# A change to a kernel

A Trainium2 kernel in Tile for eight cores. Each change is traced through the code before it is run; then its result is given, and at the end why.

## The inputs

From the reference program:

~~~python
D_MODEL = 1024
BATCH = 1
SEQ = 512
DEPTH = 2
N_META = 16
HG_HEADS = 8
HG_KDIM = 128
HG_VDIM = 128
HG_WIDTH = HG_HEADS * HG_VDIM
HG_QK_WIDTH = HG_HEADS * HG_KDIM
CHUNK = 16
AT_HEADS = 8
AT_HEAD_DIM = 64
AT_WIDTH = AT_HEADS * 2 * AT_HEAD_DIM
MIX_WIDTH = HG_WIDTH + AT_WIDTH
Q_BLOCK = 128
ROPE_THETA = 10000.0
NORM_EPS = 1e-6
F_FLOOR = 1e-30
IN_COLS = (HG_QK_WIDTH, HG_QK_WIDTH, HG_QK_WIDTH, HG_WIDTH, HG_WIDTH,
           AT_WIDTH, AT_WIDTH, AT_WIDTH, AT_WIDTH)
IN_WIDTH = 9216
kernel_name = "hymba_hgrn2_diffattn_encoder"
_drawn_inputs = setup_float32
def setup_float32(seed: int = 0) -> dict:
    key = jax.random.key(0)
    ks = jax.random.split(key, 10)
    f32 = jnp.float32
    return {
        "x": jax.random.normal(ks[0], (BATCH, SEQ, D_MODEL), f32),
        "meta_tokens": jax.random.normal(ks[1], (N_META, D_MODEL), f32),
        "norm_g": 1.0 + 0.02 * jax.random.normal(ks[2], (DEPTH, D_MODEL), f32),
        "w_in": jax.random.normal(ks[3], (DEPTH, D_MODEL, IN_WIDTH), f32) * D_MODEL ** -0.5,
        "hg_lb_logits": jax.random.normal(ks[4], (DEPTH, 2, HG_QK_WIDTH), f32),
        "hg_norm_g": 1.0 + 0.02 * jax.random.normal(ks[5], (DEPTH, HG_VDIM), f32),
        "diff_lambda": 0.1 * jax.random.normal(ks[6], (DEPTH, 4, AT_HEAD_DIM), f32),
        "diff_subln_g": 1.0 + 0.02 * jax.random.normal(ks[7], (DEPTH, 2 * AT_HEAD_DIM), f32),
        "w_out": jax.random.normal(ks[8], (DEPTH, MIX_WIDTH, D_MODEL), f32) * MIX_WIDTH ** -0.5,
        "final_norm_g": 1.0 + 0.02 * jax.random.normal(ks[9], (D_MODEL,), f32),
    }
def setup_float32(seed=0):
    import zlib
    import numpy as np
    out = dict(_drawn_inputs(seed))
    spreads = {}
    factors = {'hg_norm_g': 4.737, 'diff_subln_g': 6.23, 'final_norm_g': 2.855}
    for name, (base, spread) in spreads.items():
        noise = np.random.default_rng([zlib.crc32(name.encode()), seed]).standard_normal(out[name].shape)
        drawn = base * np.exp(spread * noise) if base else spread * noise
        out[name] = jnp.asarray(drawn.astype(out[name].dtype))
    for name, factor in factors.items():
        out[name] = (out[name] * factor).astype(out[name].dtype)
    return out
def setup_inputs():
    return {k: jnp.asarray(v).astype(jnp.bfloat16) for k, v in setup_float32(0).items()}
~~~

## The kernel

This version passes the check below.

~~~python
import math
import numpy as np
import ml_dtypes
from concourse import mybir
import concourse.bass as bass
from concourse.kernels.custom_comms import mesh
BF = mybir.dt.bfloat16
F32 = mybir.dt.float32
U8 = mybir.dt.uint8
I32 = mybir.dt.int32
ALU = mybir.AluOpType
ACTF = mybir.ActivationFunctionType
AX = mybir.AxisListType
GRP = [list(range(8))]
T = 528
NX = 512
PADT = 544
EPS = 1e-6
SLOTS = (1, 2, 0, 5, 6, 3, 7, 4, 8)
QT = [(j * 128, 128) for j in range(4)] + [(512, 16)]
LV = (1, 2, 4, 8, 16)
def input_shard_spec():
    return {}
def _tables():
    pos = np.concatenate([np.arange(16, 528), np.arange(16)]).astype(np.float32)
    inv = (10000.0 ** (-np.arange(0, 64, 2, dtype=np.float32) / 64)).astype(np.float32)
    ang = pos[None, :] * inv[:, None]
    c = np.tile(np.cos(ang), (4, 1)).astype(np.float32)
    s = np.tile(np.sin(ang), (4, 1)).astype(np.float32)
    cs = np.stack([c, s], axis=1)
    rot = np.zeros((128, 128), np.float32)
    for b in (0, 64):
        for i in range(32):
            rot[b + 32 + i, b + i] = -1.0
            rot[b + i, b + 32 + i] = 1.0
    ident = np.eye(128, dtype=np.float32)
    m4 = (np.arange(128)[:, None] % 32 == np.arange(128)[None, :] % 32).astype(np.float32)
    mats = np.stack([ident, rot, m4], axis=1).astype(ml_dtypes.bfloat16)
    masks = np.zeros((128, 6, 2, 160), np.uint8)
    s_ = np.arange(128)[:, None] % 32
    t_ = np.arange(160)[None, :] % 32
    for i, n in enumerate(LV):
        same = (s_ // (2 * n)) == (t_ // (2 * n))
        f = same & ((s_ // n) % 2 == 0) & ((t_ // n) % 2 == 1)
        b = same & ((s_ // n) % 2 == 1) & ((t_ // n) % 2 == 0)
        masks[:, i, 0] = f
        masks[:, i, 1] = b
    masks[:, 5, 0] = s_ == t_
    return cs, mats, masks
def kernel(tc, ins, outs):
    nc = tc.nc
    cs_np, mats_np, masks_np = _tables()
    cs_d = nc.inline_tensor(cs_np, name="cs_tab")
    mats_d = nc.inline_tensor(mats_np, name="mats_tab")
    masks_d = nc.inline_tensor(masks_np, name="masks_tab")
    pid = nc.sync.partition_id()
    from contextlib import ExitStack
    with ExitStack() as es:
        P = es.enter_context(tc.sbuf_pool(name="per", bufs=1))
        W2 = es.enter_context(tc.sbuf_pool(name="wk", bufs=2))
        PO = es.enter_context(tc.psum_pool(name="po", bufs=1))
        pp = {}
        PH = es.enter_context(tc.psum_pool(name="ph", bufs=1))
        PB = es.enter_context(tc.psum_pool(name="pb", bufs=2))
        def psum_phase(kind, tag):
            if pp:
                pp["es"].close()
            pe = pp["es"] = ExitStack()
            pa = pp["b"] = pe.enter_context(tc.psum_pool(name=f"p{kind}{tag}", bufs=2 if kind == "w" else 4))
            pp["ring"] = [PB, PB, PH] if kind == "w" else [PB] * 2 + [pa] * 4 + [PH]
            pp["i"] = 0
        es.callback(lambda: pp["es"].close())
        psum_phase("s", "i")
        def sm(shape=(128, 512), dt=F32):
            pool = pp["ring"][pp["i"] % len(pp["ring"])]
            pp["i"] += 1
            return pool.tile(list(shape), dt, name="sm")
        def sm_h():
            return PH.tile([128, 512], F32, name="sm")
        def lasting_only():
            pp["ring"] = [PB, PB, PH]
        def acc1():
            return PO.tile([128, 512], F32, name="o")
        dma = nc.sync.dma_start
        dma2 = nc.scalar.dma_start
        def log_tables():
            nc.scalar.preload_act_table_set("natural_log_exp_and_others")
        def tanh_tables():
            nc.scalar.preload_act_table_set("exp_and_others")
        es.enter_context(tc.manual_schedule(engines={mybir.EngineType.PE, mybir.EngineType.Activation}))
        log_tables()
        xn = P.tile([128, 4, 1024], BF, name="xn")
        xm = P.tile([16, 1024], BF, name="xm")
        mats = P.tile([128, 3, 128], BF, name="mats")
        vecs = P.tile([20, 128], BF, name="vecs")
        lbv = P.tile([4, 128], BF, name="lbv")
        xr = ins["x"][0].rearrange("(j p) d -> j p d", p=128)
        for j in range(4):
            dma(out=xn[:, j, :], in_=xr[j])
        dma2(out=mats[:], in_=mats_d[:, :, :])
        dma2(out=vecs[0:16, :], in_=ins["norm_g"][:, :].rearrange("l (k p) -> (l k) p", p=128))
        dma2(out=vecs[16:18, :], in_=ins["hg_norm_g"][:, :])
        dma2(out=vecs[18:20, :], in_=ins["diff_subln_g"][:, :])
        W = [[None] * 6 for _ in range(2)]
        masks = P.tile([128, 6, 2, 160], U8, name="masks")
        cst = P.tile([128, 2, T], F32, name="cst")
        def load_w(l):
            src = ins["w_in"][l].rearrange("(k p) c -> p k c", p=128)
            for g in range(5):
                w = P.tile([128, 8, 128], BF, name=f"w{l}_{g}")
                dma(out=w[:], in_=src[:, :, bass.ds(pid * 128 + SLOTS[g] * 1024, 128)])
                W[l][g] = w
                if l == 0 and g == 0:
                    dma(out=lbv[:], in_=ins["hg_lb_logits"][:, :, :].rearrange("l r c -> (l r) c")[:, bass.ds(pid * 128, 128)])
                    dma(out=xm[:], in_=ins["meta_tokens"][:, :])
                if l == 0 and g == 2:
                    dma(out=masks[:], in_=masks_d[:, :, :, :])
                if l == 0 and g == 3:
                    dma(out=cst[:], in_=cs_d[:, :, :])
            w = P.tile([128, 8, 4, 128], BF, name=f"w{l}_n")
            for g in range(4):
                dma(out=w[:, :, g, :], in_=src[:, :, bass.ds(pid * 128 + SLOTS[5 + g] * 1024, 128)])
            W[l][5] = w
        load_w(0)
        lamv = P.tile([128, 2, 4, 64], BF, name="lamv")
        dma(out=lamv[:].rearrange("p a b c -> p (a b c)"),
            in_=ins["diff_lambda"][:, :, :].rearrange("a b c -> (a b c)").unsqueeze(0).to_broadcast([128, 512]))
        xom = P.tile([16, 128], BF, name="xom")
        dma(out=xom[:], in_=ins["meta_tokens"][:, bass.ds(pid * 128, 128)])
        res0 = P.tile([128, 2, 256], BF, name="res0")
        for c in range(2):
            for g in range(4):
                dma(out=res0[32 * g:32 * g + 32, c, :], in_=ins["x"][0][bass.ds(pid * 32 + 256 * c, 32), 256 * g:256 * g + 256])
        wo = [None, None]
        def load_wo(l, gate=None):
            wo[l] = P.tile([128, 16, 1024], BF, name=f"wo{l}")
            src = ins["w_out"][l].rearrange("(k p) c -> p k c", p=128)
            for q in range(4):
                if gate is not None:
                    nc.gpsimd.tensor_copy(wo[l][0:1, 4 * q, 0:1], gate)
                dma(out=wo[l][:, 4 * q:4 * q + 4, :], in_=src[:, 4 * q:4 * q + 4, :])
        wo0c = P.tile([128, 16, 128], BF, name="wo0c")
        dma(out=wo0c[:], in_=ins["w_out"][0].rearrange("(k p) c -> p k c", p=128)[:, :, bass.ds(pid * 128, 128)])
        load_wo(0)
        load_w(1)
        gt = []
        for nm_, v in (("g1t", ins["norm_g"][1]), ("fgt", ins["final_norm_g"])):
            t = P.tile([128, 256], BF, name=nm_)
            for g in range(4):
                dma(out=t[32 * g:32 * g + 32, :], in_=v[256 * g:256 * g + 256].unsqueeze(0).to_broadcast([32, 256]))
            gt.append(t)
        ident = mats[:, 0, :]
        rot = mats[:, 1, :]
        halft = P.tile([128, 1], F32, name="half")
        nc.vector.memset(halft[:], 0.5)
        epst = P.tile([128, 1], F32, name="epst")
        nc.vector.memset(epst[:], EPS)
        def rsqrt(ss, nrow, ncol, denom, tag):
            y = P.tile([128, ncol], F32, name=f"ry{tag}")
            y = y[0:nrow, :]
            nc.scalar.activation(y, ss, ACTF.Ln, scale=1.0 / denom, bias=epst[0:nrow, :])
            nc.scalar.activation(y, y, ACTF.Exp, scale=-0.5)
            return y
        def newton_rsqrt(ss, nrow, ncol, denom, tag):
            v = P.tile([128, ncol], F32, name=f"nv{tag}")
            y = P.tile([128, ncol], F32, name=f"ny{tag}")
            a = P.tile([128, ncol], F32, name=f"na{tag}")
            it = P.tile([128, ncol], I32, name=f"ni{tag}")
            v, y, a, it = v[0:nrow, :], y[0:nrow, :], a[0:nrow, :], it[0:nrow, :]
            nc.vector.tensor_scalar(v, ss, 1.0 / denom, EPS, op0=ALU.mult, op1=ALU.add)
            nc.vector.tensor_scalar(it, v.bitcast(I32), 1, None, op0=ALU.logical_shift_right)
            nc.vector.tensor_scalar(y.bitcast(I32), it, -1, 0x5F3759DF, op0=ALU.mult, op1=ALU.add)
            for _ in range(2):
                nc.vector.scalar_tensor_tensor(a, y, -0.5, y, op0=ALU.mult, op1=ALU.mult)
                nc.vector.tensor_tensor(a, a, v, op=ALU.mult)
                nc.vector.scalar_tensor_tensor(y, a, 1.5, y, op0=ALU.add, op1=ALU.mult)
            return y
        zz = P.tile([128, 512], BF, name="zz")
        nc.gpsimd.memset(zz[:], 0.0)
        def fill(ps, n, cols=256):
            for _ in range(n):
                nc.tensor.matmul(ps[:, 0:cols], zz[:, 0:128], zz[:, 0:cols], start=True, stop=True)
        def warm(n, cols=512):
            fill(sm(), n, cols)
        warm(13)
        uxs = [None, None]
        def new_ux(c):
            return P.tile([128, 8, 256], BF, name=f"ux{c}")
        def new_um():
            return P.tile([128, 8, 16], BF, name="um")
        vt = P.tile([128, 20], F32, name="vt")
        vt_ps = sm((128, 1024), BF)
        nc.tensor.transpose(vt_ps[:, 0:20], vecs[:], ident[0:20, 0:20])
        nc.vector.tensor_copy(vt[:], vt_ps[:, 0:20])
        ssx = P.tile([128, 4], F32, name="ssx")
        Dx = P.tile([128, 4, 128], BF, name="Dx")
        rxs = [None, None]
        def xsq(j):
            jk = W2.tile([128, 1024], BF, name="jkx")
            if j != 1:
                nc.scalar.activation(jk[:], xn[:, j, :], ACTF.Square, accum_out=ssx[:, j:j + 1])
            else:
                nc.vector.scalar_tensor_tensor(jk[:], xn[:, j, :], 1.0, xn[:, j, :], op0=ALU.mult, op1=ALU.mult, accum_out=ssx[:, j:j + 1])
        def xrs(c):
            rx = rsqrt(ssx[:, 2 * c:2 * c + 2], 128, 2, 1024.0, f"x{c}")
            for j in (2 * c, 2 * c + 1):
                nc.vector.tensor_scalar(Dx[:, j, :], ident, rx[:, j % 2:j % 2 + 1], None, op0=ALU.mult)
        def xtr(c):
            uxs[c] = new_ux(c)
            for j in (2 * c, 2 * c + 1):
                sl = slice(128 * (j % 2), 128 * (j % 2) + 128)
                for h in range(2):
                    ps = sm()
                    for k in range(4):
                        nc.tensor.matmul(ps[:, 128 * k:128 * k + 128], xn[:, j, (4 * h + k) * 128:(4 * h + k) * 128 + 128], Dx[:, j, :], start=True, stop=True)
                    nv = 4 if h == 0 else 2
                    nc.vector.tensor_tensor(uxs[c][:, 4 * h:4 * h + nv, sl], ps[:, 0:128 * nv].rearrange("p (k t) -> p k t", k=nv),
                                            vt[:, 4 * h:4 * h + nv].unsqueeze(2).to_broadcast([128, nv, 128]), op=ALU.mult)
                    for k in range(nv, 4):
                        nc.scalar.activation(uxs[c][:, 4 * h + k, sl], ps[:, 128 * k:128 * k + 128], ACTF.Copy, scale=vt[:, 4 * h + k:4 * h + k + 1])
        xsq(0)
        xsq(1)
        xsq(2)
        xrs(0)
        xsq(3)
        xrs(1)
        xtr(0)
        tanh_tables()
        warm(2)
        xtr(1)
        jk = W2.tile([128, 1024], BF, name="jkx")
        ssm0 = P.tile([16, 1], F32, name="ssm0")
        nc.vector.scalar_tensor_tensor(jk[0:16, :], xm[:], 1.0, xm[:], op0=ALU.mult, op1=ALU.mult, accum_out=ssm0[:])
        rxm = newton_rsqrt(ssm0[:], 16, 1, 1024.0, "xm")
        Dm = P.tile([16, 16], BF, name="Dm")
        nc.vector.tensor_scalar(Dm[:], ident[0:16, 0:16], rxm, None, op0=ALU.mult)
        def meta_u(src, D, l):
            um_ = new_um()
            mps = sm()
            for k in range(8):
                nc.tensor.matmul(mps[:, 16 * k:16 * k + 16], src[:, k * 128:k * 128 + 128], D[:], start=True, stop=True)
            nc.vector.tensor_tensor(um_[:], mps[:, 0:128].rearrange("p (k t) -> p k t", k=8),
                                    vt[:, 8 * l:8 * l + 8].unsqueeze(2).to_broadcast([128, 8, 16]), op=ALU.mult)
            return um_
        lbd = P.tile([128, 2], F32, name="lbd")
        av = P.tile([128, 3, 2], F32, name="av")
        lam_init = [0.8 - 0.6 * math.exp(-0.3 * l) for l in range(2)]
        gains = P.tile([128, 2, 2], F32, name="gains")
        for l in range(2):
            nc.gpsimd.tensor_scalar(gains[:, l, 0:1], vt[:, 16 + l:17 + l], 0.5, None, op0=ALU.mult)
            nc.gpsimd.tensor_scalar(gains[:, l, 1:2], vt[:, 18 + l:19 + l], 0.5 * (1.0 - lam_init[l]), None, op0=ALU.mult)
        nlam = P.tile([128, 2], F32, name="nlam")
        ldot = P.tile([128, 4], F32, name="ldot")
        lprod = P.tile([128, 64], F32, name="lprod")
        lexp = P.tile([128, 2, 2], F32, name="lexp")
        m4f = P.tile([128, 128], F32, name="m4f")
        identf = P.tile([128, 128], F32, name="identf")
        h1 = P.tile([128, 2, 256], F32, name="h1")
        def late_setup():
            lb_ps = sm((128, 1024), BF)
            nc.tensor.transpose(lb_ps[:, 0:4], lbv[:], ident[0:4, 0:4])
            lbt = P.tile([128, 4], F32, name="lbt")
            nc.vector.tensor_copy(lbt[:], lb_ps[:, 0:4])
            nc.gpsimd.tensor_tensor(lbd[:], lbt[:, 2:4], lbt[:, 0:2], op=ALU.subtract)
            nc.scalar.activation(lbd[:], lbd[:], ACTF.Tanh, scale=0.5)
            nc.gpsimd.tensor_scalar(av[:, 0, :], lbd[:], -0.25, 0.25, op0=ALU.mult, op1=ALU.add)
            nc.gpsimd.tensor_scalar(av[:, 1, :], av[:, 0, :], -1.0, 1.0, op0=ALU.mult, op1=ALU.add)
            nc.gpsimd.tensor_scalar(av[:, 2, :], av[:, 0, :], -1.0, None, op0=ALU.mult)
            nc.gpsimd.tensor_copy(m4f[:], mats[:, 2, :])
            nc.gpsimd.tensor_copy(identf[:], ident)
            for l in range(2):
                for i in range(2):
                    nc.vector.scalar_tensor_tensor(lprod[:], lamv[:, l, 2 * i, :], 1.0, lamv[:, l, 2 * i + 1, :],
                                                   op0=ALU.mult, op1=ALU.mult, accum_out=ldot[:, 2 * l + i:2 * l + i + 1])
            nc.scalar.activation(lexp[:].rearrange("p a b -> p (a b)"), ldot[:], ACTF.Exp)
            nc.gpsimd.tensor_tensor(nlam[:], lexp[:, :, 1], lexp[:, :, 0], op=ALU.subtract)
            for l in range(2):
                nc.gpsimd.tensor_scalar(nlam[:, l:l + 1], nlam[:, l:l + 1], lam_init[l], None, op0=ALU.subtract)
        XP = P.tile([128, 2, PADT], BF, name="XP")
        XS = P.tile([128, 2, PADT], BF, name="XS")
        q0 = P.tile([128, PADT], BF, name="q0")
        for x in (XP, XS):
            nc.gpsimd.memset(x[:, :, T:PADT], 0.0)
        nc.gpsimd.memset(q0[:, T:PADT], 0.0)
        KF, QG = XS[:, 0, :], XS[:, 1, :]
        QF, KG = XP[:, 0, :], XP[:, 1, :]
        qks = {g: P.tile([128, PADT], BF, name=f"qr{g}") for g in (3, 4)}
        nc.gpsimd.memset(qks[3][:, T:PADT], 0.0)
        sos = [P.tile([128, 2, 5], F32, name=f"so{l}") for l in range(2)]
        for so_ in sos:
            nc.gpsimd.memset(so_[:], 1.0)
        SEG = ((0, 256), (256, T))
        SC = ((0, 1), (2, 3, 4))
        def cstart(c, g):
            return 128 * c + 32 * g if c < 4 else 512
        def layer(l, uxs, um):
            nq = 5 if l == 0 else 4
            def projT(g, s):
                ps = sm()
                for k in range(8):
                    nc.tensor.matmul(ps[:, 0:256], W[l][g][:, k, :], uxs[s][:, k, :], start=(k == 0), stop=(k == 7))
                if s == 1:
                    for k in range(8):
                        nc.tensor.matmul(ps[:, 256:272], W[l][g][:, k, :], um[0][:, k, :], start=(k == 0), stop=(k == 7))
                return ps
            Tt = P.tile([128, 2, T], F32, name="T1_")
            kdst = (XS[:, 0, :], XP[:, 1, :])
            def hg_gate(d, s):
                a0, a1 = SEG[s]
                n = a1 - a0
                ps = projT(d, s)
                th = W2.tile([128, 272], F32, name="th")
                nc.scalar.activation(th[:, 0:n], ps[:, 0:n], ACTF.Tanh, scale=0.5)
                if l == 0:
                    a, b, na = 0.5, 0.5, -0.5
                else:
                    a, b, na = (av[:, i, d:d + 1] for i in range(3))
                nc.scalar.activation(Tt[:, d, a0:a1], th[:, 0:n], ACTF.Identity, scale=a, bias=halft[:] if l == 0 else b)
                nc.vector.tensor_scalar(Tt[:, d, a0:a1], Tt[:, d, a0:a1], 1e-30, None, op0=ALU.max)
                nc.scalar.activation(kdst[d][:, a0:a1], th[:, 0:n], ACTF.Identity, scale=na, bias=halft[:] if l == 0 else a)
            def hg_q(s):
                a0, a1 = SEG[s]
                ps = projT(2, s)
                nc.scalar.copy(q0[:, a0:a1], ps[:, 0:a1 - a0])
                nc.vector.tensor_tensor(XP[:, 0, a0:a1], q0[:, a0:a1], Tt[:, 0, a0:a1], op=ALU.mult)
                nc.gpsimd.tensor_tensor(XS[:, 1, a0:a1], q0[:, a0:a1], Tt[:, 1, a0:a1], op=ALU.mult)
            hs = {}
            def update(s, n, Tc):
                a0 = SEG[s][0]
                L = (SEG[s][1] if n <= 8 else a0 + 256) - a0
                nb = L // n
                xb = XP[:, :, a0:a0 + L].rearrange("p a (b h n) -> p a b h n", h=2, n=n)[:, :, :, 1, :]
                xa = XS[:, :, a0:a0 + L].rearrange("p a (b h n) -> p a b h n", h=2, n=n)[:, :, :, 0, :]
                tv = Tc[:, :, 0:nb].rearrange("p a (b h) -> p a b h", h=2)
                shp = [128, 2, nb // 2, n]
                if n < 128:
                    nc.vector.tensor_tensor(xb, xb, tv[:, :, :, 0].unsqueeze(3).to_broadcast(shp), op=ALU.mult)
                    nc.gpsimd.tensor_tensor(xa, xa, tv[:, :, :, 1].unsqueeze(3).to_broadcast(shp), op=ALU.mult)
                else:
                    for d in range(2):
                        nc.vector.tensor_scalar(xb[:, d, 0, :], xb[:, d, 0, :], tv[:, d, 0, 0:1], None, op0=ALU.mult)
                        nc.vector.tensor_scalar(xa[:, d, 0, :], xa[:, d, 0, :], tv[:, d, 0, 1:2], None, op0=ALU.mult)
                Tn = P.tile([128, 2, nb // 2], F32, name=f"T{2 * n}_{s}")
                nc.vector.tensor_tensor(Tn[:], tv[:, :, :, 0], tv[:, :, :, 1], op=ALU.mult)
                return Tn
            def hg_levels(s):
                cs_ = SC[s]
                w = 32 * len(cs_)
                js = (2 * s, 2 * s + 1)
                Sc = P.tile([128, 2, w], BF, name=f"Sc{s}")
                nc.gpsimd.memset(Sc[:], 0.0)
                dg = sm()
                for ci, c in enumerate(cs_):
                    for d, k_ in enumerate((KF, KG)):
                        for g in range(4):
                            b = cstart(c, g)
                            nc.tensor.matmul(dg[32 * g:32 * g + 32, 32 * ci:32 * ci + 32], k_[:, b:b + 32], q0[:, b:b + 32],
                                             start=(d == 0), stop=(d == 1), tile_position=(0, 32 * g))
                nc.vector.copy_predicated(Sc[:, 0, :], masks[:, 5, 0, 0:w], dg[:, 0:w])
                Tc = Tt[:, :, SEG[s][0]:SEG[s][1]]
                for i, n in enumerate(LV):
                    pc = sm()
                    for d, (k_, q_) in enumerate(((KF, QF), (KG, QG))):
                        for ci, c in enumerate(cs_):
                            for g in range(4):
                                b = cstart(c, g)
                                o = w * d + 32 * ci
                                nc.tensor.matmul(pc[32 * g:32 * g + 32, o:o + 32], k_[:, b:b + 32], q_[:, b:b + 32],
                                                 start=True, stop=True, tile_position=(0, 32 * g))
                    Tn = update(s, n, Tc)
                    nc.vector.copy_predicated(Sc[:], masks[:, i, :, 0:w], pc[:, 0:2 * w].rearrange("p (a b) -> p a b", a=2))
                    Tc = Tn
                    yield
                o0 = 256 * s
                hs["Sd", s] = P.tile([128, 256], BF, name=f"Sds{s}")
                Sds = hs["Sd", s][:].rearrange("p (j t) -> p j t", j=2)
                for n in (32, 64):
                    Sd = sm()
                    for j in js:
                        for b in range(64 // n):
                            a0 = 2 * n * b
                            b0 = a0 + n
                            ca, cb = 128 * j + a0, 128 * j + b0
                            nc.tensor.matmul(Sd[a0:a0 + n, cb - o0:cb - o0 + n], KF[:, ca:ca + n], QF[:, cb:cb + n],
                                             start=True, stop=True, tile_position=(0, a0))
                            nc.tensor.matmul(Sd[b0:b0 + n, ca - o0:ca - o0 + n], KG[:, cb:cb + n], QG[:, ca:ca + n],
                                             start=True, stop=True, tile_position=(0, b0))
                    if n == 32:
                        for ji in range(2):
                            for d in range(2):
                                for g in range(4):
                                    o = Sd[32 * g:32 * g + 32, 128 * ji + 32 * g:128 * ji + 32 * g + 32]
                                    nc.tensor.matmul(o, ident[:, 32 * g:32 * g + 32], Sc[:, d, 32 * ji:32 * ji + 32],
                                                     start=(d == 0), stop=(d == 1), tile_position=(0, 32 * g))
                    Tc = update(s, n, Tc)
                    Sdr = Sd[:, 0:256].rearrange("p (j t) -> p j t", j=2)
                    for h in range(2):
                        c0 = 64 * (h if n == 32 else 1 - h)
                        nc.scalar.copy(Sds[64 * h:64 * h + 64, :, c0:c0 + 64], Sdr[64 * h:64 * h + 64, :, c0:c0 + 64])
                    yield
                if l == 0 and s == 1:
                    hs["mm"] = P.tile([16, 16], BF, name="Smm")
                    nc.gpsimd.tensor_tensor(hs["mm"][:], Sc[0:16, 0, 64:80], Sc[0:16, 1, 64:80], op=ALU.add)
                S1p = sm()
                for i in js:
                    j = i ^ 1
                    k_, q_ = (KF, QF) if i < j else (KG, QG)
                    nc.tensor.matmul(S1p[:, 128 * i - o0:128 * i - o0 + 128], k_[:, 128 * i:128 * i + 128], q_[:, 128 * j:128 * j + 128], start=True, stop=True)
                hs["T", s] = update(s, 128, Tc)
                hs["S1", s] = P.tile([128, 256], BF, name=f"S1s{s}")
                nc.scalar.copy(hs["S1", s][:], S1p[:, 0:256])
                yield
            def hg_cross():
                hs["S2"] = P.tile([128, 1024], BF, name="S2s")
                for hf in range(2):
                    S2p = sm()
                    for i in (2 * hf, 2 * hf + 1):
                        j0 = 2 if hf == 0 else 0
                        k_, q_ = (KF, QF) if hf == 0 else (KG, QG)
                        nc.tensor.matmul(S2p[:, 256 * (i % 2):256 * (i % 2) + 256], k_[:, 128 * i:128 * i + 128], q_[:, 128 * j0:128 * j0 + 256], start=True, stop=True)
                    (nc.scalar.copy if hf else nc.vector.tensor_copy)(hs["S2"][:, 512 * hf:512 * hf + 512], S2p[:])
                for d in range(2 if l == 0 else 1):
                    nc.vector.tensor_scalar(XP[:, d, 256:512], XP[:, d, 256:512], hs["T", 0][:, d, 0:1], None, op0=ALU.mult)
                yield
                Smf_p = sm()
                nc.tensor.matmul(Smf_p[0:16, :], KF[:, 512:528], QF[:, 0:512], start=True, stop=True)
                hs["mf"] = P.tile([16, 512], BF, name="Smf")
                nc.scalar.copy(hs["mf"][:], Smf_p[0:16, :])
                if l == 0:
                    Smb_p = sm()
                    for i in range(4):
                        nc.tensor.matmul(Smb_p[:, 16 * i:16 * i + 16], KG[:, 128 * i:128 * i + 128], QG[:, 512:528], start=True, stop=True)
                    hs["mb"] = P.tile([128, 64], BF, name="Smb")
                    nc.scalar.copy(hs["mb"][:], Smb_p[:, 0:64])
                yield
            qk = {g: qks[g] for g in (3, 4)}
            def rope_proj(g, s):
                a0, a1 = SEG[s]
                n = a1 - a0
                ps = projT(g, s)
                qc = W2.tile([128, 272], BF, name="qc")
                qs = W2.tile([128, 272], BF, name="qs")
                if g == 3 and s == 0:
                    qf = W2.tile([128, 272], F32, name="qf")
                    nc.scalar.copy(qf[:, 0:n], ps[:, 0:n])
                    src, eng = qf, nc.gpsimd
                else:
                    src, eng = ps, nc.vector
                eng.tensor_tensor(qc[:, 0:n], src[:, 0:n], cst[:, 0, a0:a1], op=ALU.mult)
                eng.tensor_tensor(qs[:, 0:n], src[:, 0:n], cst[:, 1, a0:a1], op=ALU.mult)
                return g, s, qc, qs
            def rope_mix(g, s, qc, qs):
                a0, a1 = SEG[s]
                n = a1 - a0
                pr = sm()
                nc.tensor.matmul(pr[:, 0:n], ident, qc[:, 0:n], start=True, stop=False)
                nc.tensor.matmul(pr[:, 0:n], rot, qs[:, 0:n], start=False, stop=True)
                nc.scalar.activation(qk[g][:, a0:a1], pr[:, 0:n], ACTF.Copy, scale=0.125 if g == 3 else 1.0)
            V = P.tile([128, 5, 2, 128], BF, name="V")
            G = P.tile([128, 5, 2, 128], BF, name="G")
            wn = W[l][5]
            def nat(j, part):
                ps = sm()
                for k in range(8):
                    nc.tensor.matmul(ps[:, 0:256], uxs[j // 2][:, k, 128 * (j % 2):128 * (j % 2) + 128], wn[:, k, 2 * part:2 * part + 2, :].rearrange("p a b -> p (a b)"),
                                     start=(k == 0), stop=(k == 7))
                src = ps[:, 0:256]
                if part == 0:
                    nc.scalar.copy(V[:, j, :, :].rearrange("p a b -> p (a b)"), src)
                else:
                    sg = W2.tile([128, 256], F32, name="sg")
                    nc.scalar.activation(sg[:], src, ACTF.Tanh, scale=0.5)
                    nc.vector.scalar_tensor_tensor(G[:, j, :, :].rearrange("p a b -> p (a b)"), sg[:], 1.0, src, op0=ALU.add, op1=ALU.mult)
            def nat_meta():
                ps = sm()
                gs = range(4) if l == 0 else range(2)
                for k in range(8):
                    for g in gs:
                        nc.tensor.matmul(ps[32 * g:32 * g + 16, 0:128], um[0][:, k, :], wn[:, k, g, :], start=(k == 0), stop=(k == 7), tile_position=(0, 32 * g))
                for g in range(2):
                    nc.scalar.copy(V[0:16, 4, g, :], ps[32 * g:32 * g + 16, 0:128])
                if l == 0:
                    for g in range(2):
                        src = ps[64 + 32 * g:80 + 32 * g, 0:128]
                        sg = W2.tile([128, 256], F32, name="sg")
                        nc.scalar.activation(sg[0:16, 0:128], src, ACTF.Tanh, scale=0.5)
                        nc.vector.scalar_tensor_tensor(G[0:16, 4, g, :], sg[0:16, 0:128], 1.0, src, op0=ALU.add, op1=ALU.mult)
            rp = {}
            lev = [None, None]
            def op_g0(s): hg_gate(0, s)
            def op_g1(s): hg_gate(1, s)
            def op_q(s):
                hg_q(s)
                lev[s] = hg_levels(s)
            def op_r3(s): rp[3, s] = rope_proj(3, s)
            def op_r4(s): rp[4, s] = rope_proj(4, s)
            def op_m3(s): rope_mix(*rp[3, s])
            def op_m4(s): rope_mix(*rp[4, s])
            def op_s(s): next(lev[s])
            def op_V(j): nat(j, 0)
            def op_G(j): nat(j, 1)
            def op_um(_): um.append(meta_u(xm, Dm, 0) if l == 0 else meta_u(umn[0], ident[0:16, 0:16], 1))
            def op_nm(_): nat_meta()
            def op_late(_): late_setup()
            hgx = hg_cross()
            def op_x(_): next(hgx)
            ops = dict(g0=op_g0, g1=op_g1, q=op_q, r3=op_r3, r4=op_r4, m3=op_m3, m4=op_m4, s=op_s, V=op_V, G=op_G, um=op_um, nm=op_nm,
                       late=op_late, x=op_x)
            if l == 0:
                plan = """g0:0 g1:0 q:0 r3:0 s:0 um:1 g0:1 s:0 g1:1 s:0 q:1 s:0 r4:0 s:1 s:0 r3:1 s:1 s:0 V:0 m3:0 r4:1 s:1 s:0 V:1 m4:0 s:1 s:0 G:0 m3:1 G:1 s:1
                    m4:1 late:0 s:1 G:2 b:0 s:1 nm:0 s:1 G:3"""
                plan2 = """S:4 e0:4 x:0 V:2 S:0 x:0 e0:0 e1:0 d:0 V:3 Tr:4 ev:4 S:1 ho:0 e0:1 e1:1 d:1 S:2 hq:0 PV:4 Tr:0 ev:0 e0:2 e1:2 d:2 w:2 Tr:1 ev:1 ho:1
                    PV:0 S:3 hq:1 om:0 PV:1 e0:3 e1:3 nw:0 d:3 fH:0 w:3 Tr:2 ev:2 log:0 PV:2 w:2 Tr:3 ev:3 tH:0 fA:0 mg:0 tA:0 PV:3 fB:0 mx:0 p0:0 pA:0"""
            else:
                plan = """g0:0 g1:0 q:0 r3:0 s:0 r4:0 s:0 m3:0 G:0 s:0 m4:0 G:1 s:0 V:0 s:0 V:1 s:0 s:0 s:0 um:1 g0:1 g1:1 q:1 r3:1
                    s:1 r4:1 s:1 wo:1 m3:1 G:2 s:1 m4:1 G:3 s:1 b:0 nm:0 s:1 V:2 s:1"""
                plan2 = """S:0 e0:0 e1:0 d:0 s:1 V:3 s:1 S:1 x:0 e0:1 e1:1 d:1 x:0 Tr:0 S:2 ev:0 ho:0 hq:0 ho:1 e0:2 e1:2 d:2 Tr:1 ev:1
                    PV:0 S:3 hq:1 PV:1 e0:3 e1:3 nw:0 d:3 fH:0 w:3 Tr:2 ev:2 log:0 PV:2 w:2 Tr:3 ev:3 tH:0 fA:0 tA:0 PV:3 fB:0 p0:0 pA:0"""
            ops["wo"] = lambda _: load_wo(1, um[0][0:1, 0, 0:1])
            def op_w(n):
                R["pre"] = sm()
                fill(R["pre"], n)
            ops["w"] = op_w
            ops["b"] = lambda _: lasting_only()
            ops["log"] = lambda _: log_tables()
            if l:
                psum_phase("s", f"a{l}")
            for i_, o in enumerate(plan.split()):
                nm_, v_ = o.split(":")
                ops[nm_](int(v_))
                if i_ == 0:
                    yield
            psum_phase("w", f"b{l}")
            qr, kr = qk[3], qk[4]
            so = sos[l]
            po = acc1()
            bigs = [pp["b"].tile([128, 1024], F32, name="big") for _ in range(2)]
            oas = {0: po[:, 0:256], 1: bigs[0][:, 768:1024]}
            R = {}
            OM = P.tile([16, 2, 128], F32, name="OM")
            at = {}
            def S(j):
                t0, n = QT[j]
                e = at[j] = {}
                if j == 4:
                    e["ps"] = bigs[0:1]
                    for c in range(2):
                        for a, b in ((0, 512), (512, 528)):
                            nc.tensor.matmul(bigs[0][32 * c:32 * c + 32, a:b], qr[64 * c:64 * c + 64, 512:544], kr[64 * c:64 * c + 64, a:b], start=True, stop=True,
                                             tile_position=(64 * c, 32 * c))
                    n = 64
                else:
                    e["ps"] = bigs
                    for c in range(2):
                        for a, b in ((0, 512), (512, 528)):
                            nc.tensor.matmul(bigs[c][0:n, a:b], qr[64 * c:64 * c + 64, t0:t0 + n], kr[64 * c:64 * c + 64, a:b], start=True, stop=True,
                                             tile_position=(64 * c, 0))
                e["n"] = n
                for nm_ in ("sums", "nm", "rr"):
                    e[nm_] = W2.tile([128, 2], F32, name=nm_)
                e["D"] = W2.tile([128, 2, 128], BF, name="D")
                e["P"] = [W2.tile([128, T], BF, name=f"p{c}") for c in range(len(e["ps"]))]
            def soft(j, c):
                e = at[j]
                n = e["n"]
                ps, nm, sums, rr, D = e["ps"][c], e["nm"], e["sums"], e["rr"], e["D"]
                nc.vector.reduce_max(nm[0:n, c:c + 1], ps[0:n, 0:T], axis=AX.X, negate=True)
                nc.scalar.activation(e["P"][c][0:n, :], ps[0:n, 0:T], ACTF.Exp, bias=nm[0:n, c:c + 1], accum_out=sums[0:n, c:c + 1])
                if j == 4:
                    nc.vector.reciprocal(rr[0:64, 0:1], sums[0:64, 0:1])
                    sel = mats[:, 2, 0:16]
                    nc.vector.tensor_scalar(D[0:32, 0, 0:16], sel[0:32, :], rr[0:32, 0:1], None, op0=ALU.mult)
                    nc.vector.tensor_scalar(D[32:64, 0, 0:16], sel[32:64, :], rr[32:64, 0:1], nlam[32:64, l:l + 1], op0=ALU.mult, op1=ALU.mult)
            def soft_d(j):
                e = at[j]
                sums, rr, D = e["sums"], e["rr"], e["D"]
                nc.vector.reciprocal(rr[:], sums[:])
                eng = nc.vector if j == 3 else nc.gpsimd
                eng.tensor_scalar(D[:, 0, :], ident, rr[:, 0:1], None, op0=ALU.mult)
                eng.tensor_scalar(D[:, 1, :], ident, rr[:, 1:2], nlam[:, l:l + 1], op0=ALU.mult, op1=ALU.mult)
            def Tr(j):
                e = at[j]
                n, pn, D = e["n"], QT[j][1], e["D"]
                nP = len(e["P"])
                ptp = e["ptp"] = R.pop("pre", None) or sm()
                for kt in range(4):
                    for c in range(nP):
                        nc.tensor.matmul(ptp[:, 128 * kt:128 * kt + pn], e["P"][c][0:n, 128 * kt:128 * kt + 128], D[0:n, c, 0:pn], start=(c == 0), stop=(c == nP - 1))
                ptp2 = e["ptp2"] = po[:, 384:512]
                for c in range(nP):
                    nc.tensor.matmul(ptp2[0:16, 0:pn], e["P"][c][0:n, 512:528], D[0:n, c, 0:pn], start=(c == 0), stop=(c == nP - 1))
            def ev(j):
                e = at[j]
                pn = QT[j][1]
                src = e["ptp"][:].rearrange("p (a b) -> p a b", a=4)
                pts = e["pts"] = P.tile([128, 4, 128], BF, name=f"pts{j % 3}")
                nc.vector.tensor_copy(pts[:, 0:3, 0:pn], src[:, 0:3, 0:pn])
                nc.scalar.copy(pts[:, 3, 0:pn], src[:, 3, 0:pn])
                pts2 = e["pts2"] = P.tile([16, 128], BF, name=f"pts2{j % 3}")
                nc.scalar.copy(pts2[:, 0:pn], e["ptp2"][0:16, 0:pn])
            def PV(j):
                e = at[j]
                pn = QT[j][1]
                i = 0 if j == 4 else j // 2
                o = oas[i][:, 128 * (j % 2):128 * (j % 2) + 128] if j < 4 else po[0:16, 256:384]
                for kt in range(4):
                    nc.tensor.matmul(o, e["pts"][:, kt, 0:pn], V[:, kt, 1, :], start=(kt == 0), stop=False)
                nc.tensor.matmul(o, e["pts2"][:, 0:pn], V[0:16, 4, 1, :], start=False, stop=True)
                if j == 4:
                    nc.scalar.copy(OM[:, 1, :], o)
                sq_acc(o, pn, 1, j)
            def sq_acc(o, n, half, j):
                jk = W2.tile([128, 128], BF, name="jk")
                nc.scalar.activation(jk[0:n, :], o, ACTF.Square, accum_out=so[0:n, half, j:j + 1])
            def hg_out(h):
                oh = R["oh"]
                for j in (2 * h, 2 * h + 1):
                    o = oh[:, 128 * j:128 * j + 128]
                    s, jj = j // 2, j % 2
                    nc.tensor.matmul(o, hs["Sd", s][:, 128 * jj:128 * jj + 128], V[:, j, 0, :], start=True, stop=False)
                    nc.tensor.matmul(o, hs["S1", s][:, 128 * (1 - jj):128 * (1 - jj) + 128], V[:, j ^ 1, 0, :], start=False, stop=False)
                    for i in ((2, 3) if j < 2 else (0, 1)):
                        nc.tensor.matmul(o, hs["S2"][:, 256 * i + 128 * jj:256 * i + 128 * jj + 128], V[:, i, 0, :], start=False, stop=False)
                    nc.tensor.matmul(o, hs["mf"][:, 128 * j:128 * j + 128], V[0:16, 4, 0, :], start=False, stop=True)
            def hg_meta():
                om = bigs[1][0:16, 640:768]
                for i in range(4):
                    nc.tensor.matmul(om, hs["mb"][:, 16 * i:16 * i + 16], V[:, i, 0, :], start=(i == 0), stop=False)
                nc.tensor.matmul(om, hs["mm"][:], V[0:16, 4, 0, :], start=False, stop=True)
                nc.scalar.copy(OM[:, 0, :], om)
                sq_acc(om, 16, 0, 4)
            def hg_sq(h):
                for j in (2 * h, 2 * h + 1):
                    sq_acc(R["oh"][:, 128 * j:128 * j + 128], 128, 0, j)
            def finish(O, half, js, name):
                if name == "B":
                    y = rsqrt(so[:, half, js[0]:js[-1] + 1], 128, len(js), 128.0, f"o{name}")
                else:
                    y = R["y"][:, 5 * half + js[0]:5 * half + js[-1] + 1]
                M = P.tile([128, len(js), 128], BF, name=f"M{name}")
                for i, j in enumerate(js):
                    nc.vector.scalar_tensor_tensor(M[:, i, :], O[:, 128 * i:128 * i + 128], y[:, i:i + 1], G[:, j, half, :], op0=ALU.mult, op1=ALU.mult)
                def rest():
                    tp = sm((128, 1024), BF)
                    for i in range(len(js)):
                        nc.tensor.transpose(tp[:, 128 * i:128 * i + 128], M[:, i, :], ident)
                    nh = len(js) // 2
                    mx = P.tile([128, 8, nh, 32], BF, name=f"mx{name}")
                    nc.scalar.activation(mx[:].rearrange("p r h t -> p h r t"),
                                         tp[:, 0:256 * nh].rearrange("p (h r t) -> p h r t", h=nh, r=8), ACTF.Copy, scale=gains[:, l, half:half + 1])
                    r = P.tile([128, 8, 32 * nh], BF, name=f"r{name}")
                    mesh.tile_mesh_alltoall_device(tc, r[:], mx[:].rearrange("p r h t -> p r (h t)"), replica_groups=GRP)
                    return r
                return rest
            def meta_gate():
                y = R["y"][0:16, :]
                Mm = P.tile([16, 2, 128], BF, name="Mm")
                for half in range(2):
                    nc.vector.scalar_tensor_tensor(Mm[:, half, :], OM[:, half, :], y[:, 5 * half + 4:5 * half + 5], G[0:16, 4, half, :], op0=ALU.mult, op1=ALU.mult)
                return Mm
            def meta_mix(Mm):
                tpm = sm((128, 1024), BF)
                for half in range(2):
                    nc.tensor.transpose(tpm[:, 16 * half:16 * half + 16], Mm[:, half, :], ident[0:16, 0:16])
                mxm = P.tile([128, 2, 16], BF, name="mxm")
                nc.vector.tensor_tensor(mxm[:], tpm[:, 0:32].rearrange("p (a b) -> p a b", a=2),
                                        gains[:, l, :].unsqueeze(2).to_broadcast([128, 2, 16]), op=ALU.mult)
                evm = P.tile([128, 8, 32], BF, name="evm")
                mesh.tile_mesh_allgather_device(tc, evm[:], mxm[:].rearrange("p a b -> p (a b)"), "R p f -> S p R f", replica_groups=GRP)
                return evm
            def out_start(c):
                pf = bigs[1][:, 0:256] if c else sm_h()
                if l == 0:
                    nc.tensor.matmul(pf[:, 0:256], ident, res0[:, c, :], start=True, stop=False)
                else:
                    nc.tensor.matmul(pf[:, 0:256], identf[:], h1[:, c, :], start=True, stop=False)
                return pf
            def out_half(pf, ev, half, c):
                for r in range(8):
                    for g in range(4):
                        nc.tensor.matmul(pf[32 * g:32 * g + 32, 0:256], ev[:, r, 32 * c:32 * c + 32], wo[l][:, 8 * half + r, 256 * g:256 * g + 256],
                                         start=False, stop=(half == 1 and r == 7), tile_position=(0, 32 * g))
            ops["S"] = S
            ops["e0"] = lambda j: soft(j, 0)
            ops["e1"] = lambda j: soft(j, 1)
            ops["d"] = soft_d
            ops["Tr"], ops["ev"], ops["PV"] = Tr, ev, PV
            def op_ho(h):
                if h == 0:
                    R["oh"] = sm_h()
                    pp["ring"] = [PB]
                    fill(R["oh"], 4)
                hg_out(h)
            def op_hq(h): hg_sq(h)
            def op_nw(_): R["y"] = newton_rsqrt(so[:].rearrange("p a b -> p (a b)"), 128, 10, 128.0, "so")
            def op_om(_): hg_meta()
            def op_fA(_): R["fA"] = finish(oas[0], 1, (0, 1), "A")
            def op_fB(_): R["fB"] = finish(oas[1], 1, (2, 3), "B")
            def op_fH(_): R["fH"] = finish(R["oh"], 0, (0, 1, 2, 3), "H")
            def op_mg(_): R["Mm"] = meta_gate()
            def op_mx(_): R["evm"] = meta_mix(R["Mm"])
            def op_t(x):
                def f(_): R["r" + x] = R["f" + x]()
                return f
            def op_p0(_):
                R["pf0"] = out_start(0)
                out_half(R["pf0"], R["rH"], 0, 0)
            def op_pA(_): out_half(R["pf0"], R["rA"], 1, 0)
            ops.update(p0=op_p0, pA=op_pA, ho=op_ho, hq=op_hq, nw=op_nw, om=op_om, mg=op_mg, mx=op_mx, fA=op_fA, fB=op_fB, fH=op_fH, tA=op_t("A"), tB=op_t("B"), tH=op_t("H"),)
            for o in plan2.split():
                nm_, v_ = o.split(":")
                ops[nm_](int(v_))
            R.update(start=out_start, outp=out_half, tB=R["fB"])
            yield R
        umn = []
        def meta_out(evm):
            pm = sm()
            for i in range(16):
                half, r = i // 8, i % 8
                nc.tensor.matmul(pm[0:16, 0:128], evm[:, r, 16 * half:16 * half + 16], wo0c[:, i, :], start=(i == 0), stop=(i == 15))
            hm = P.tile([16, 128], F32, name="hm")
            nc.vector.tensor_tensor(hm[:], pm[0:16, 0:128], xom[:], op=ALU.add)
            hma = P.tile([16, 8, 128], F32, name="hma")
            mesh.tile_mesh_allgather_device(tc, hma[:], hm[:], "R p f -> S p R f", replica_groups=GRP)
            hmf = hma[:].rearrange("p a b -> p (a b)")
            jk = W2.tile([128, 1024], BF, name="jkx")
            ssm = P.tile([16, 1], F32, name="ssm")
            nc.vector.scalar_tensor_tensor(jk[0:16, :], hmf, 1.0, hmf, op0=ALU.mult, op1=ALU.mult, accum_out=ssm[:])
            ym = newton_rsqrt(ssm[:], 16, 1, 1024.0, "m")
            umn.append(P.tile([16, 1024], BF, name="umn"))
            nc.vector.tensor_scalar(umn[0][:], hmf, ym, None, op0=ALU.mult)
        def n_sq(pf, tag):
            jk = W2.tile([128, 256], BF, name="jkf")
            fs = P.tile([128, 1], F32, name=f"fs{tag}")
            nc.scalar.activation(jk[:], pf[:, 0:256], ACTF.Square, accum_out=fs[:])
            return fs
        def n_sum(fs):
            fps = sm()
            nc.tensor.matmul(fps[:, 0:1], m4f[:], fs[:], start=True, stop=True)
            return fps
        def n_scale(pf, fps, gtile, tag):
            fr = rsqrt(fps[:, 0:1], 128, 1, 1024.0, f"f{tag}")
            ob = P.tile([128, 256], BF, name=f"ob{tag}")
            nc.vector.scalar_tensor_tensor(ob[:], pf[:, 0:256], fr, gtile[:], op0=ALU.mult, op1=ALU.mult)
            return ob
        def gather_u(c, pf, ob):
            nc.vector.tensor_copy(h1[:, c, :], pf[:, 0:256])
            tp = sm((128, 1024), BF)
            for b in range(2):
                nc.tensor.transpose(tp[:, 128 * b:128 * b + 128], ob[:, 128 * b:128 * b + 128], ident)
            us = P.tile([128, 8, 32], BF, name=f"us{c}")
            nc.scalar.copy(us[:].rearrange("p (g b) t -> p b g t", b=2), tp[:, 0:256].rearrange("p (b g t) -> p b g t", b=2, g=4))
            uxs1[c] = new_ux(c)
            mesh.tile_mesh_allgather_device(tc, uxs1[c][:], us[:], "R p k t -> S p k (R t)", replica_groups=GRP)
        oev = P.tile([128, 2, 8, 256], BF, name="xn")
        def emit(c, pf, ob):
            mesh.tile_mesh_allgather_device(tc, oev[:, c, :, :], ob[:], "R p f -> S p R f", replica_groups=GRP)
            orr = outs[0][0][256 * c:256 * c + 256, :].rearrange("(r t) c -> t r c", r=8)
            for g in range(4):
                (dma2 if g % 2 and c else dma)(out=orr[:, :, 256 * g:256 * g + 256], in_=oev[32 * g:32 * g + 32, c, :, :])
        def finish_layer(l, lay, use, nxt):
            R = next(lay)
            pf0 = R["pf0"]
            fs0 = n_sq(pf0, "0")
            rB = R["tB"]()
            fps0 = n_sum(fs0)
            ob0 = n_scale(pf0, fps0, gt[l], "0")
            pf1 = R["start"](1)
            R["outp"](pf1, R["rH"], 0, 1)
            use(0, pf0, ob0)
            R["outp"](pf1, rB, 1, 0)
            fs1 = n_sq(pf1, "1")
            fps1 = n_sum(fs1)
            if l == 0:
                meta_out(R["evm"])
            ob1 = n_scale(pf1, fps1, gt[l], "1")
            use(1, pf1, ob1)
            nxt()
        uxs1 = [None, None]
        lay0 = layer(0, uxs, [])
        next(lay0)
        lay1 = layer(1, uxs1, [])
        def begin1():
            tanh_tables()
            next(lay1)
        finish_layer(0, lay0, gather_u, begin1)
        finish_layer(1, lay1, emit, lambda: None)
~~~

## The check

Each version is built for the chip and then run in the instruction-level simulator with its race detector on. The run must end, and the outputs must be finite and agree with the reference within bounds. A version can fail by a data race, a semaphore race, a deadlock, NaN or inf, wrong values, a read of memory that it has not written, or a refusal by the build. The simulator fills memory that was never written with NaN and refuses most reads of bytes that still belong to an earlier tile. Tile gives a tile its slot at its first write; tiles of one tag take their slots in the order in which the code first writes them, while other ready work may be reordered; a deadlock over slots is found when the kernel is built. The race detector takes semaphore waits and drains, with what follows from them, as order. Queue order serves between TensorE's matmuls and transposes, except in the row-tile case below; on another engine it does not order a compute instruction's write after an earlier compute instruction's read, whatever the distance. It also counts as data races, when nothing orders them, two engines on one PSUM bank and 32-partition quadrant, reads included; two matmuls from different row tiles of one tiling mode into one bank and quadrant; and two Pool instructions in which different Q7 cores both read or both write the same 16 partitions, the cores being counted from each operand's start partition. A wait on an engine's compute instruction covers its earlier compute instructions. Most reads of SBUF or PSUM bytes last written under another tensor's name are refused, padding included.

## Change 1, to the kernel above

~~~diff
--- before.py
+++ after.py
@@ -508,20 +508,21 @@
                        late=op_late, x=op_x)
             if l == 0:
                 plan = """g0:0 g1:0 q:0 r3:0 s:0 um:1 g0:1 s:0 g1:1 s:0 q:1 s:0 r4:0 s:1 s:0 r3:1 s:1 s:0 V:0 m3:0 r4:1 s:1 s:0 V:1 m4:0 s:1 s:0 G:0 m3:1 G:1 s:1
-                    m4:1 late:0 s:1 G:2 b:0 s:1 nm:0 s:1 G:3"""
-                plan2 = """S:4 e0:4 x:0 V:2 S:0 x:0 e0:0 e1:0 d:0 V:3 Tr:4 ev:4 S:1 ho:0 e0:1 e1:1 d:1 S:2 hq:0 PV:4 Tr:0 ev:0 e0:2 e1:2 d:2 w:2 Tr:1 ev:1 ho:1
-                    PV:0 S:3 hq:1 om:0 PV:1 e0:3 e1:3 nw:0 d:3 fH:0 w:3 Tr:2 ev:2 log:0 PV:2 w:2 Tr:3 ev:3 tH:0 fA:0 mg:0 tA:0 PV:3 fB:0 mx:0 p0:0 pA:0"""
+                    m4:1 late:0"""
+                plan2 = """S:4 s:1 e0:4 G:2 S:0 s:1 e0:0 e1:0 nm:0 d:0 V:2 s:1 Tr:4 ev:4 S:1 V:3 x:0 e0:1 e1:1 d:1 x:0 G:3 Tr:0 ev:0 S:2 ho:0 hq:0 ho:1
+                    PV:4 e0:2 e1:2 d:2 Tr:1 ev:1 PV:0 S:3 hq:1 om:0 PV:1 e0:3 e1:3 nw:0 d:3 w:3 Tr:2 ev:2 log:0 PV:2 w:2 Tr:3 ev:3 fH:0 PV:3 tH:0 fB:0 fA:0 w:4 tA:0
+                    p0:0 tB:0 pA:0 mg:0 mx:0"""
             else:
                 plan = """g0:0 g1:0 q:0 r3:0 s:0 r4:0 s:0 m3:0 G:0 s:0 m4:0 G:1 s:0 V:0 s:0 V:1 s:0 s:0 s:0 um:1 g0:1 g1:1 q:1 r3:1
-                    s:1 r4:1 s:1 wo:1 m3:1 G:2 s:1 m4:1 G:3 s:1 b:0 nm:0 s:1 V:2 s:1"""
-                plan2 = """S:0 e0:0 e1:0 d:0 s:1 V:3 s:1 S:1 x:0 e0:1 e1:1 d:1 x:0 Tr:0 S:2 ev:0 ho:0 hq:0 ho:1 e0:2 e1:2 d:2 Tr:1 ev:1
-                    PV:0 S:3 hq:1 PV:1 e0:3 e1:3 nw:0 d:3 fH:0 w:3 Tr:2 ev:2 log:0 PV:2 w:2 Tr:3 ev:3 tH:0 fA:0 tA:0 PV:3 fB:0 p0:0 pA:0"""
+                    s:1 r4:1 s:1 wo:1 m3:1 s:1 m4:1"""
+                plan2 = """S:0 s:1 e0:0 e1:0 G:2 s:1 d:0 nm:0 S:1 s:1 G:3 e0:1 e1:1 d:1 V:2 s:1 Tr:0 ev:0 V:3 s:1 S:2 x:0 e0:2 e1:2 d:2 x:0 Tr:1 ev:1 PV:0
+                    ho:0 ho:1 S:3 hq:0 hq:1 PV:1 e0:3 e1:3 nw:0 d:3 w:3 Tr:2 ev:2 log:0 PV:2 w:2 Tr:3 ev:3 fH:0 PV:3 tH:0 fB:0 fA:0 w:4 tA:0 p0:0 tB:0 pA:0"""
+            ops["b"] = lambda _: lasting_only()
             ops["wo"] = lambda _: load_wo(1, um[0][0:1, 0, 0:1])
             def op_w(n):
                 R["pre"] = sm()
                 fill(R["pre"], n)
             ops["w"] = op_w
-            ops["b"] = lambda _: lasting_only()
             ops["log"] = lambda _: log_tables()
             if l:
                 psum_phase("s", f"a{l}")
@@ -641,7 +642,7 @@
                 for i, j in enumerate(js):
                     nc.vector.scalar_tensor_tensor(M[:, i, :], O[:, 128 * i:128 * i + 128], y[:, i:i + 1], G[:, j, half, :], op0=ALU.mult, op1=ALU.mult)
                 def rest():
-                    tp = sm((128, 1024), BF)
+                    tp = (R.pop("pre", None) or sm())[:].bitcast(BF)
                     for i in range(len(js)):
                         nc.tensor.transpose(tp[:, 128 * i:128 * i + 128], M[:, i, :], ident)
                     nh = len(js) // 2
@@ -710,7 +711,7 @@
             for o in plan2.split():
                 nm_, v_ = o.split(":")
                 ops[nm_](int(v_))
-            R.update(start=out_start, outp=out_half, tB=R["fB"])
+            R.update(start=out_start, outp=out_half)
             yield R
         umn = []
         def meta_out(evm):
@@ -762,7 +763,7 @@
             R = next(lay)
             pf0 = R["pf0"]
             fs0 = n_sq(pf0, "0")
-            rB = R["tB"]()
+            rB = R["rB"]
             fps0 = n_sum(fs0)
             ob0 = n_scale(pf0, fps0, gt[l], "0")
             pf1 = R["start"](1)
~~~

### Trace

**Step 1. The hunks in order.**
- Plan strings, layer 0: `b:0` is dropped, and the last three `s:1` plus `G:2`, `nm:0`, `G:3` move into `plan2`. `fH` moves after `ev:3`, `PV:4` after `ho:1`, `mg`/`mx` to the end. `w:4` and `tB:0` are new. Touches PB, PH, `bigs`, `po`.
- Plan strings, layer 1: five `s:1` plus `G:2`, `G:3`, `nm:0`, `V:2` move into `plan2`.
- `ops["b"]`: moved up, no longer called.
- `rest()`: `tp` becomes `(R.pop("pre", None) or sm())[:].bitcast(BF)`.
- `R.update` loses `tB`. `finish_layer` reads `R["rB"]`.

**Step 2. Generator counts.** `hg_levels` yields 5 (LV) + 2 (32, 64) + 1 = 8 times; a ninth `next` raises.
- Layer 0 `s:0`: 8 in plan. Layer 0 `s:1`: after `r4:0`, `r3:1`, `r4:1`, `m4:0`, `G:1` = 5, then after `S:4`, `S:0`, `V:2` = 8.
- Layer 1 `s:0`: 8. `s:1`: after `r3:1`, `r4:1`, `m3:1` = 3, then after `S:0`, `G:2`, `S:1`, `V:2`, `V:3` = 8.
- `hg_cross` yields twice, and `x:0` appears twice in each layer, always after the eighth `s:1`. So `hs["T", 0]` and all level updates precede the rescaling of `XP[:, d, 256:512]`. No StopIteration, no reordered update.

**Step 3. Are the inputs of the moved work ready?** Layer 0 `ho:0` reads `hs["Sd"]`, `hs["S1"]`, `hs["S2"]`, `hs["mf"]`, V 0..3 and `V[0:16, 4, 0]`. Before it stand V:0, V:1, V:2, V:3, `nm:0` and both `x`. `om:0` reads `hs["mm"]`, written in the eighth `s:1`, and `hs["mb"]`, written in the second `x`. `e0:4` needs `nlam`, from `late:0` at the end of plan. Layer 1: `V:3 s:1 S:2 x:0 ... x:0 Tr:1 ev:1 PV:0 ho:0`, all present. `PV:0` reads V 0..3 and meta V; `V:3` and `nm:0` are ahead. G:2, G:3 precede `fH`/`fB`. `S(j)` needs m3/m4 of both segments: the last is `m4:1` at plan's end.

**Step 4. Does dropping `b:0` break the phase change?** `late:0` or `m4:1` may now hold a tile of the closing four-bank pool. `psum_phase("w", ...)` closes it and `bigs` takes the banks: 1 (PO) + 1 (PH) + 2 (PB) + 2×2 = 8 banks. Those tiles' readers (`rope_mix`'s ACT copy, the `lbt` copy) are issued before S:4 and need nothing from it. The first write of `big` can wait for their release without a cycle. Then the ring is `[PB, PB, PH]`, set by `psum_phase` itself, which is what `lasting_only` would set.

**Step 5. PSUM slots in `plan2` under fixed PE and ACT order.** Can a tile wait for a reader that comes later? Tiles of `s:1`, G, V, `nm`, `x` are written and read within one op. `ho:0` takes PH; earlier PH users were read in earlier ops. From there the ring is `[PB]`.
- `w:3` takes slot A, `Tr:2` pops it, `ev:2` reads it.
- `w:2` takes slot B, Tr:3, ev:3.
- `tH` takes A and its ACT copy follows at once. `w:4` takes B, `tA` pops it, copy follows. `tB` takes A. `mx` takes B.
- `p0` calls `sm_h()`: `oh` was last read by `fH`, before `p0`.
No held tile blocks a later one.

**Step 6. SBUF ring slots (bufs=2) and `pts`.** Layer 0: p0 writes are e0:4, e0:0, e0:1, e0:2, e0:3. The third needs Tr:4 (earlier), the fourth Tr:0 (earlier), the fifth Tr:1 (earlier). D follows the same pattern: d:1 after Tr:4, d:2 after Tr:0, d:3 after Tr:1. Layer 1: e0:2 is the third and follows Tr:0; e0:3 follows Tr:1. `pts{j % 3}`: `pts1` belongs to j=4 and then j=1. PV:4 is later than before; is it still before ev:1? The order is `PV:4 e0:2 e1:2 d:2 Tr:1 ev:1`, so yes. `pts0`: j=0, then j=3 after PV:0.

**Step 7. PSUM contents and row tiles.** S:4's c=1 uses row tile 64 into quadrant 1 of `bigs[0]`, then S:0's c=0 writes there from row tile 0. Between them `e0:4` reads those bytes, and S:0 must wait for that read. In `po`, OM's region 256:384, `ptp2` 384:512 and `oas[0]` 0:256 share a bank. Each accumulation there is contiguous in PE order, and the PSUM page of the Trainium skill says that a start clears bits, not data. So Tr:3's start leaves `oas[0]` for `fA`. PV:2 and PV:3 write `bigs[0]` 768:1024 after S:3; `e0:3` has read the scores. `om` sits after S:3 as before, and its start leaves 512:528 intact for `e1:3`.

**Step 8. `pf0` open across `tB`.** p0 opens a group in PH; `tB` transposes into a PB bank, then pA continues with `start=False`. Between p0 and pA nothing starts in PH, since the ring is `[PB]`. Bits stay set. In layer 0 `mg`/`mx` follow pA, also in PB.

**Step 9. The new `tp`.** 512 fp32 = 2048 bytes; as BF up to 1024 columns. `finish` H uses 4·128 = 512, A and B 256, in bounds under either reading of the width. Transpose output is bf16 like `M`, as the PSUM page requires of transposes. `fill` wrote only zeros under the same tile, and the transposes replace every column read. Counts are even and aligned.

**Step 10. Statistics and tables.** `nw:0` reads all of `so`; half 1 columns 2, 3 hold 1.0 from the memset or unused values. Columns 0, 1, 4 of half 1 and 0..4 of half 0 are written by PV:0, PV:1, PV:4, `hq`, `om`, all earlier. `fB` runs its own `rsqrt` after PV:3, with `log:0` ahead. Are there Tanh calls after `log:0`? The last are in G:3 and `nm:0`, both before. Exp for softmax ends with e1:3, before `log:0`.

**Step 11. Exchanges.** The order H, A, B, then mx is equal on all eight cores. `tB`'s transposes queue behind p0, which waits on `rH`; H was sent by every core before its p0, so no core waits on a send placed behind it. `R["rB"]` is set by `op_t("B")` before the yield in both layers. The mesh internals are not printed. Consumers `meta_out` and `R["evm"]` keep their places.

**Step 12. Weighing.** No fault was met. The riskiest new access is the transposes into the bitcast `pre` tile in `tA`, closed by `R.pop("pre", None)` handing over one tile filled by `w:4` with no other reader. After it comes PV:4's late read of `pts1`, closed by its place before `ev:1`. The forecast is that this version passes; what doubt remains lies in the size-changing bitcast and the unseen mesh code.

Verdict before the run: it passes the check (chance of passing: 86 in 100).

### Result

The version passed the check.

## Why change 1 passed

A near version deadlocked:

~~~text
concourse.bass_interp.DeadlockException: Deadlock detected!
Tile p0_1143 (needed by I-1167, InstActivation from kernel.py::569) is waiting for a slot of tag 'p0' (without tag= or offset=, a tile's tag is its name) of pool 'wk' (bufs=2); all of that tag's slots are held by p0_1051, p0_993.
Tile sm_1196 (needed by I-1197, InstMatmult from kernel.py::589) is waiting for a slot of tag 'sm' (without tag= or offset=, a tile's tag is its name) of pool 'pb' (bufs=2); all of that tag's slots are held by sm_1173, sm_1177.
If the tiles on a line above must be live at the same time, raise bufs= for their tag or give some of them another tag.
[cut]
~~~

From that version to this one:

~~~diff
--- before.py
+++ after.py
@@ -510,5 +510,5 @@
                 plan = """g0:0 g1:0 q:0 r3:0 s:0 um:1 g0:1 s:0 g1:1 s:0 q:1 s:0 r4:0 s:1 s:0 r3:1 s:1 s:0 V:0 m3:0 r4:1 s:1 s:0 V:1 m4:0 s:1 s:0 G:0 m3:1 G:1 s:1
                     m4:1 late:0"""
-                plan2 = """S:4 s:1 e0:4 G:2 S:0 s:1 e0:0 e1:0 nm:0 d:0 V:2 s:1 S:1 V:3 x:0 e0:1 e1:1 d:1 x:0 G:3 Tr:4 ev:4 Tr:0 S:2 ev:0 ho:0 hq:0 ho:1
+                plan2 = """S:4 s:1 e0:4 G:2 S:0 s:1 e0:0 e1:0 nm:0 d:0 V:2 s:1 Tr:4 ev:4 S:1 V:3 x:0 e0:1 e1:1 d:1 x:0 G:3 Tr:0 ev:0 S:2 ho:0 hq:0 ho:1
                     PV:4 e0:2 e1:2 d:2 Tr:1 ev:1 PV:0 S:3 hq:1 om:0 PV:1 e0:3 e1:3 nw:0 d:3 w:3 Tr:2 ev:2 log:0 PV:2 w:2 Tr:3 ev:3 fH:0 PV:3 tH:0 fB:0 fA:0 w:4 tA:0
                     p0:0 tB:0 pA:0 mg:0 mx:0"""
~~~

The place most easily broken is the two-slot tag `p0` of pool `wk`, with PE and Activation held to program order by `manual_schedule`. `soft` first writes `e["P"][0]` with the Exp activation, and `Tr` is its last reader. Layer 0 writes `p0` in the order e0:4, e0:0, e0:1, e0:2, e0:3, so e0:1 must wait for Tr:4.

The near version issues `e0:1 e1:1 d:1 x:0 G:3 Tr:4`. Its message has `p0_1143`, needed by an activation, waiting on `p0_993` and `p0_1051` (by write order, those of e0:4 and e0:0). A matmul waits for `sm_1196`, Tr:4's `ptp`, because `sm_1173` and `sm_1177` hold both `pb` slots. Counting `sm()` calls round the ring `[PB, PB, PH]` gives those slots to `Smf_p` and `Smb_p` of the second `x:0`, and puts G:3's `ps` in PH. Both `Smf_p` and `Smb_p` are read by Activation copies, queued behind the stuck Exp. Exp waits for Tr:4, Tr:4 for a bank, and the bank's reader for Exp.

This version has `Tr:4 ev:4 S:1`, so Tr:4 precedes e0:1. Tr:0 precedes e0:2 and Tr:1 precedes e0:3. Layer 1 writes `p0` for 0, 1, 2, 3, with Tr:0 before e0:2 and Tr:1 before e0:3.

The deciding rule, slots given at first write and two per tag, comes from the check's text and the message.

On a chip. No chip run of this version is shown, and a pass in the simulator leaves that open.

The trace in hindsight. The forecast was right. Step 6 decided it: "The third needs Tr:4 (earlier)" is the dependence that the near version breaks.

Step 1 is false in "five `s:1` plus": the layer 1 plan had six and keeps three, so three move; `plan2` goes from two to five. Step 2's totals of eight are right.

Step 10 is false for layer 1 in "0..4 of half 0 are written": that layer has no `om:0` or `PV:4`, so column 4 of both halves keeps the memset's 1.0, which no gate there uses.

Step 12 ranked the bitcast tile as riskiest, where the near version shows the `p0` order to be fragile.

The result settles the doubts on the bitcast and, in the simulator only, the unprinted mesh code of step 11.

To carry over. When softmax and transpose steps are reordered with PE and Activation in fixed order, list the first writes that these two engines make of each two-slot tag, and check that the last reader of the tile two back is issued before each such write, above all where the PSUM tiles between them are evacuated by that same Activation queue.
